# Placement of the last two experts' intermediates and the final gate rows in spare weight-ring tiles

A Trainium2 kernel in Tile, reviewed for correctness before it was run.

## The reference

~~~python
import jax, jax.numpy as jnp
from jax import lax
import numpy as np
D_MODEL = 1024
BATCH = 1
SEQ = 256
DEPTH = 1
GRID_W = 64
CTX_LEN = 256
HGRN_HEADS = 4
HGRN_DK = 128
HGRN_DV = 128
HGRN_W = HGRN_HEADS * HGRN_DK
GLA_HEADS = 4
GLA_DK = 64
GLA_DV = 128
GLA_WK = GLA_HEADS * GLA_DK
GLA_WV = GLA_HEADS * GLA_DV
GLA_GATE_RANK = 16
GLA_GATE_NORMALIZER = 16.0
CHUNK = 64
IN_SIZES = (HGRN_W, HGRN_W, HGRN_W, HGRN_W, HGRN_W,
            GLA_WK, GLA_WK, GLA_WV, GLA_GATE_RANK, GLA_GATE_RANK, GLA_WV,
            D_MODEL, D_MODEL)
IN_DIM = sum(IN_SIZES)
N_EXPERTS = 32
TOP_K = 4
D_EXPERT = 1024
SWIGLU_LIMIT = 7.0
SWIGLU_ALPHA = 1.702
MOE_BLOCK = 256
NORM_EPS = 1e-6
kernel_name = "hybrid_hgrn2_gla_moe_prefix_dit"
def _rms_norm(x, w):
    xf = x.astype(jnp.float32)
    y = xf * lax.rsqrt(jnp.mean(xf * xf, axis=-1, keepdims=True) + NORM_EPS) * w.astype(jnp.float32)
    return y.astype(x.dtype)
def _split_points():
    pts, acc = [], 0
    for s in IN_SIZES[:-1]:
        acc += s
        pts.append(acc)
    return pts
def _heads(t, n_heads):
    b_, l_, w_ = t.shape
    return t.reshape(b_, l_, n_heads, w_ // n_heads).transpose(0, 2, 1, 3)
def _gated_chunk_scan(q, k, v, log_g, s0):
    b_, h_, l_, _ = q.shape
    dv = v.shape[-1]
    n = l_ // CHUNK
    def to_chunks(t):
        return jnp.moveaxis(t.astype(jnp.float32).reshape(b_, h_, n, CHUNK, t.shape[-1]), 2, 0)
    incl = jnp.tril(jnp.ones((CHUNK, CHUNK), dtype=bool))[:, :, None]
    def step(state, inp):
        qc, kc, vc, gc = inp
        cum = jnp.cumsum(gc, axis=2)
        rel = cum[:, :, :, None, :] - cum[:, :, None, :, :]
        decay = jnp.exp(jnp.where(incl, rel, -jnp.inf))
        scores = jnp.einsum('bhid,bhjd,bhijd->bhij', qc, kc, decay)
        o = (jnp.einsum('bhij,bhjv->bhiv', scores, vc)
             + jnp.einsum('bhid,bhdv->bhiv', qc * jnp.exp(cum), state))
        last = cum[:, :, -1:, :]
        k_dec = kc * jnp.exp(last - cum)
        state = jnp.exp(last[:, :, 0, :, None]) * state + jnp.einsum('bhjd,bhjv->bhdv', k_dec, vc)
        return state, o
    s_fin, o = lax.scan(step, s0, (to_chunks(q), to_chunks(k), to_chunks(v), to_chunks(log_g)))
    o = jnp.moveaxis(o, 0, 2).reshape(b_, h_, l_, dv)
    return o, s_fin
def _zero_state(seq):
    q, v = seq[0], seq[3]
    return jnp.zeros((q.shape[0], q.shape[1], q.shape[3], v.shape[3]), jnp.float32)
def _bidir_scan(seq, s0_f, s0_b):
    q, kf, kb, v, gf, gb = seq
    flip = lambda t: jnp.flip(t, axis=2)
    o_f, s_f = _gated_chunk_scan(q, kf, v, gf, s0_f)
    o_b, s_b = _gated_chunk_scan(flip(q), flip(kb), flip(v), flip(gb), s0_b)
    return o_f + flip(o_b), s_f, s_b
def _hgrn2_inputs(q, z_f, z_b, i, lb):
    def gates(z, lb_d):
        z = z.astype(jnp.float32)
        log_f = jnp.log(lb_d + (1.0 - lb_d) * jax.nn.sigmoid(z))
        key = (1.0 - lb_d) * jax.nn.sigmoid(-z)
        return _heads(key, HGRN_HEADS), _heads(log_f, HGRN_HEADS)
    kf, gf = gates(z_f, lb[0])
    kb, gb = gates(z_b, lb[1])
    return (_heads(q, HGRN_HEADS), kf, kb, _heads(i, HGRN_HEADS), gf, gb)
def _gla_inputs(q, k, v, r_f, r_b, gk_w2, gk_b):
    gf = jax.nn.log_sigmoid((r_f @ gk_w2[0] + gk_b[0]).astype(jnp.float32)) / GLA_GATE_NORMALIZER
    gb = jax.nn.log_sigmoid((r_b @ gk_w2[1] + gk_b[1]).astype(jnp.float32)) / GLA_GATE_NORMALIZER
    kh = _heads(k, GLA_HEADS)
    return (_heads(q * (GLA_DK ** -0.5), GLA_HEADS), kh, kh, _heads(v, GLA_HEADS),
            _heads(gf, GLA_HEADS), _heads(gb, GLA_HEADS))
def _head_readout(o, norm_w, gate):
    o = o * lax.rsqrt(jnp.mean(o * o, axis=-1, keepdims=True) + NORM_EPS) * norm_w.astype(jnp.float32)
    b_, h_, l_, dv = o.shape
    o = o.transpose(0, 2, 1, 3).reshape(b_, l_, h_ * dv)
    return (o * jax.nn.silu(gate.astype(jnp.float32))).astype(gate.dtype)
def _hybrid_mixer(h_lat, h_ctx, need_ctx_out, w_in, lb, hgrn_norm_w, gla_gk_w2, gla_gk_b,
                  gla_norm_w, w_up_a, w_up_b, w_o):
    split_at = _split_points()
    def prepare(h):
        (qa, za_f, za_b, ia, oga, qb, kb, vb, rb_f, rb_b, ogb, mga, mgb) = jnp.split(h @ w_in, split_at, axis=-1)
        seq_a = _hgrn2_inputs(qa, za_f, za_b, ia, lb)
        seq_b = _gla_inputs(qb, kb, vb, rb_f, rb_b, gla_gk_w2, gla_gk_b)
        return seq_a, seq_b, (oga, ogb, mga, mgb)
    def merge(o_a, o_b, gates):
        oga, ogb, mga, mgb = gates
        y_a = _head_readout(o_a, hgrn_norm_w, oga) @ w_up_a
        y_b = _head_readout(o_b, gla_norm_w, ogb) @ w_up_b
        return (jax.nn.sigmoid(mga) * y_a + jax.nn.sigmoid(mgb) * y_b) @ w_o
    ctx_a, ctx_b, ctx_gates = prepare(h_ctx)
    oc_a, sa_f, sa_b = _bidir_scan(ctx_a, _zero_state(ctx_a), _zero_state(ctx_a))
    oc_b, sb_f, sb_b = _bidir_scan(ctx_b, _zero_state(ctx_b), _zero_state(ctx_b))
    lat_a, lat_b, lat_gates = prepare(h_lat)
    ol_a, _, _ = _bidir_scan(lat_a, sa_f, sa_b)
    ol_b, _, _ = _bidir_scan(lat_b, sb_f, sb_b)
    out_lat = merge(ol_a, ol_b, lat_gates)
    out_ctx = merge(oc_a, oc_b, ctx_gates) if need_ctx_out else None
    return out_lat, out_ctx
def _moe(xt, w_router, b_router, w_gate, b_gate, w_up, b_up, w_down, b_down):
    t_ = xt.shape[0]
    logits = (xt @ w_router).astype(jnp.float32) + b_router.astype(jnp.float32)
    top_val, top_idx = lax.top_k(logits, TOP_K)
    probs = jax.nn.softmax(top_val, axis=-1)
    n_pairs = t_ * TOP_K
    flat_e = top_idx.reshape(-1)
    flat_tok = jnp.arange(n_pairs, dtype=jnp.int32) // TOP_K
    flat_w = probs.reshape(-1)
    order = jnp.argsort(flat_e)
    e_sorted, tok_sorted, w_sorted = flat_e[order], flat_tok[order], flat_w[order]
    counts = jnp.zeros((N_EXPERTS,), jnp.int32).at[flat_e].add(1)
    padded = (counts + MOE_BLOCK - 1) // MOE_BLOCK * MOE_BLOCK
    padded_end = jnp.cumsum(padded)
    padded_start = padded_end - padded
    start = jnp.cumsum(counts) - counts
    rank = jnp.arange(n_pairs, dtype=jnp.int32) - start[e_sorted]
    dest = padded_start[e_sorted] + rank
    n_blocks = -(-n_pairs // MOE_BLOCK) + N_EXPERTS
    p_len = n_blocks * MOE_BLOCK
    tok_pad = jnp.full((p_len,), t_, jnp.int32).at[dest].set(tok_sorted)
    w_pad = jnp.zeros((p_len,), jnp.float32).at[dest].set(w_sorted)
    block_expert = jnp.minimum(
        jnp.searchsorted(padded_end, jnp.arange(n_blocks, dtype=jnp.int32) * MOE_BLOCK, side='right'),
        N_EXPERTS - 1)
    xt_pad = jnp.concatenate([xt, jnp.zeros((1, xt.shape[1]), xt.dtype)], axis=0)
    def expert_block(args):
        tok_b, e = args
        xb = xt_pad[tok_b]
        g = jnp.minimum(xb @ w_gate[e] + b_gate[e], SWIGLU_LIMIT)
        u = jnp.clip(xb @ w_up[e] + b_up[e], -SWIGLU_LIMIT, SWIGLU_LIMIT)
        act = g * jax.nn.sigmoid(SWIGLU_ALPHA * g) * (u + 1.0)
        return act @ w_down[e] + b_down[e]
    ys = lax.map(expert_block, (tok_pad.reshape(n_blocks, MOE_BLOCK), block_expert))
    ys = ys.reshape(p_len, -1) * w_pad[:, None].astype(ys.dtype)
    return jax.ops.segment_sum(ys, tok_pad, num_segments=t_ + 1)[:t_]
def setup_inputs(seed: int = 0) -> dict:
    key = jax.random.key(seed)
    ks = jax.random.split(key, 27)
    nrm = lambda k, shape, s: jax.random.normal(k, shape, jnp.float32) * s
    gain = lambda k, shape: 1.0 + 0.02 * jax.random.normal(k, shape, jnp.float32)
    D, E, F = D_MODEL, N_EXPERTS, D_EXPERT
    return {
        "x": nrm(ks[0], (BATCH, SEQ, D), 1.0),
        "c": nrm(ks[1], (BATCH, D), 1.0),
        "ctx": nrm(ks[2], (BATCH, CTX_LEN, D), 1.0),
        "c_ctx": nrm(ks[3], (D,), 1.0),
        "w_ada": nrm(ks[4], (DEPTH, D, 6 * D), 0.5 * D ** -0.5),
        "b_ada": nrm(ks[5], (DEPTH, 6 * D), 0.01),
        "g_pre_mix": gain(ks[6], (DEPTH, D)),
        "g_post_mix": gain(ks[7], (DEPTH, D)),
        "g_pre_ffn": gain(ks[8], (DEPTH, D)),
        "g_post_ffn": gain(ks[9], (DEPTH, D)),
        "w_in": nrm(ks[10], (DEPTH, D, IN_DIM), D ** -0.5),
        "hgrn_lb": nrm(ks[11], (DEPTH + 1, 2, HGRN_W), 0.1),
        "hgrn_norm_w": gain(ks[12], (DEPTH, HGRN_DV)),
        "gla_gk_w2": nrm(ks[13], (DEPTH, 2, GLA_GATE_RANK, GLA_WK), GLA_GATE_RANK ** -0.5),
        "gla_gk_b": nrm(ks[14], (DEPTH, 2, GLA_WK), 0.1),
        "gla_norm_w": gain(ks[15], (DEPTH, GLA_DV)),
        "w_up_a": nrm(ks[16], (DEPTH, HGRN_W, D), HGRN_W ** -0.5),
        "w_up_b": nrm(ks[17], (DEPTH, GLA_WV, D), GLA_WV ** -0.5),
        "w_o": nrm(ks[18], (DEPTH, D, D), D ** -0.5),
        "w_router": nrm(ks[19], (DEPTH, D, E), D ** -0.5),
        "b_router": nrm(ks[20], (DEPTH, E), 0.01),
        "w_gate": nrm(ks[21], (DEPTH, E, D, F), D ** -0.5),
        "b_gate": nrm(ks[22], (DEPTH, E, F), 0.01),
        "w_up": nrm(ks[23], (DEPTH, E, D, F), D ** -0.5),
        "b_up": nrm(ks[24], (DEPTH, E, F), 0.01),
        "w_down": nrm(ks[25], (DEPTH, E, F, D), F ** -0.5),
        "b_down": nrm(ks[26], (DEPTH, E, D), 0.01),
    }
def reference(x, c, ctx, c_ctx, w_ada, b_ada, g_pre_mix, g_post_mix, g_pre_ffn, g_post_ffn,
              w_in, hgrn_lb, hgrn_norm_w, gla_gk_w2, gla_gk_b, gla_norm_w, w_up_a, w_up_b, w_o,
              w_router, b_router, w_gate, b_gate, w_up, b_up, w_down, b_down):
    lb_all = jnp.cumsum(jax.nn.softmax(hgrn_lb.astype(jnp.float32), axis=0), axis=0)
    b_, l_, d_ = x.shape
    for layer in range(DEPTH):
        last = layer == DEPTH - 1
        mod = jax.nn.silu(c) @ w_ada[layer] + b_ada[layer]
        sh1, sc1, gt1, sh2, sc2, gt2 = jnp.split(mod[:, None, :], 6, axis=-1)
        cmod = jnp.split(jax.nn.silu(c_ctx) @ w_ada[layer] + b_ada[layer], 6)
        h = _rms_norm(x, g_pre_mix[layer]) * (1.0 + sc1) + sh1
        hc = _rms_norm(ctx, g_pre_mix[layer]) * (1.0 + cmod[1]) + cmod[0]
        mix_l, mix_c = _hybrid_mixer(h, hc, not last, w_in[layer], lb_all[layer], hgrn_norm_w[layer],
                                     gla_gk_w2[layer], gla_gk_b[layer], gla_norm_w[layer],
                                     w_up_a[layer], w_up_b[layer], w_o[layer])
        x = x + gt1 * _rms_norm(mix_l, g_post_mix[layer])
        h2 = _rms_norm(x, g_pre_ffn[layer]) * (1.0 + sc2) + sh2
        ffn = _moe(h2.reshape(b_ * l_, d_), w_router[layer], b_router[layer], w_gate[layer], b_gate[layer],
                   w_up[layer], b_up[layer], w_down[layer], b_down[layer]).reshape(b_, l_, d_)
        x = x + gt2 * _rms_norm(ffn, g_post_ffn[layer])
        if not last:
            ctx = ctx + cmod[2] * _rms_norm(mix_c, g_post_mix[layer])
            hc2 = _rms_norm(ctx, g_pre_ffn[layer]) * (1.0 + cmod[4]) + cmod[3]
            lc = ctx.shape[1]
            ffn_c = _moe(hc2.reshape(b_ * lc, d_), w_router[layer], b_router[layer], w_gate[layer], b_gate[layer],
                         w_up[layer], b_up[layer], w_down[layer], b_down[layer]).reshape(b_, lc, d_)
            ctx = ctx + cmod[5] * _rms_norm(ffn_c, g_post_ffn[layer])
    return x
_drawn_inputs = setup_inputs
def setup_inputs(seed=0):
    import zlib
    import numpy as np
    out = dict(_drawn_inputs(seed))
    spreads = {}
    factors = {'g_post_mix': 4.354,
     'g_post_ffn': 8.0,
     'hgrn_norm_w': 7.767,
     'gla_norm_w': 4.674,
     'b_router': 2.9,
     'b_gate': 8.0,
     'b_up': 8.0,
     'b_down': 8.0}
    for name, (base, spread) in spreads.items():
        noise = np.random.default_rng([zlib.crc32(name.encode()), seed]).standard_normal(out[name].shape)
        drawn = base * np.exp(spread * noise) if base else spread * noise
        out[name] = __import__('jax').numpy.asarray(drawn.astype(out[name].dtype))
    for name, factor in factors.items():
        out[name] = (out[name] * factor).astype(out[name].dtype)
    return out
~~~

## The kernel before

This version deadlocked:

~~~text
DeadlockException: Deadlock detected!
Tile wt_32674 (needed by I-32731, InstTensorCopy from kernel.py::923) is waiting for a slot of tag 'wt' (without tag= or offset=, a tile's tag is its name) of pool 'ring_c' (bufs=4); all of that tag's slots are held by wt_31823, wt_32008, wt_32010, wt_32012.
If the tiles on a line above must be live at the same time, raise bufs= for their tag or give some of them another tag.
  line 1227, in kernel: with _tile.TileContext(nc) as tc:
~~~

Parts that the change does not touch are left out, as marked.

~~~python
from contextlib import ExitStack
import concourse.bass as bass
import concourse.tile as tile
from concourse import mybir
from concourse.masks import make_identity
from concourse._compat import with_exitstack
F32 = mybir.dt.float32
F32R = mybir.dt.float32r
I32 = mybir.dt.int32
BF16 = mybir.dt.bfloat16
U32 = mybir.dt.uint32
AF = mybir.ActivationFunctionType
ALU = mybir.AluOpType
AX = mybir.AxisListType
ENG = mybir.EngineType
PSUM = bass.MemoryType.PSUM
P = 128
D = 1024
KT = D // P
L = 256
T = 512
NB = T // P
EPS = 1e-6
NE = 32
SLOTS = 64
BASE = 32
WIDE = 30
UNIT = 2048
URGENT = 2000
RING_A = 4
RING_B = 8
RING_C = 4
RING_X = 2
RING_D = 3
REST = 12
WARM = 21
# ... lines 37 to 39 left out
CLOCK_N = 2
CLOCK_E = 29
BLOCKS = (0, 2, 1, 3)
C_ZB, C_IA, C_OGA, C_QB, C_VB, C_R, C_OGB, C_MGA, C_MGB = (
# ... lines 44 to 53 left out
):
# ... lines 55 to 66 left out
    const = ctx.enter_context(tc.tile_pool(name="const", bufs=1, side="left"))
    rings = [ctx.enter_context(tc.tile_pool(name="ring_a", bufs=RING_A, side="left"))]
    slots = [0] * RING_A
    scan_ctx = ExitStack()
    scan = scan_ctx.enter_context(tc.tile_pool(name="scan", bufs=1, side="left"))
    mix_ctx, mid_ctx = ExitStack(), ExitStack()
    mix = mix_ctx.enter_context(tc.tile_pool(name="mix", bufs=1, side="right"))
    mid = mid_ctx.enter_context(tc.tile_pool(name="mid", bufs=1, side="right"))
    ps_ctx = ExitStack()
    pb = ps_ctx.enter_context(tc.tile_pool(name="pb", bufs=3, space=PSUM))
    px = ps_ctx.enter_context(tc.tile_pool(name="px", bufs=2, space=PSUM))
    psc = ps_ctx.enter_context(tc.tile_pool(name="psc", bufs=1, space=PSUM))
    po = ps_ctx.enter_context(tc.tile_pool(name="po", bufs=2, space=PSUM))
# ... lines 80 to 86 left out
    def load_more():
        while at["load"] < min(at["done"] + len(slots), at["until"]):
# ... lines 89 to 91 left out
            t = pool.tile([P, UNIT], F32, name="wt")
# ... lines 93 to 96 left out
    def ring(name, n):
        return ctx.enter_context(tc.tile_pool(name=name, bufs=n, side="left", reuse_waits="tile"))
# ... lines 99 to 151 left out
    x_sb = mid.tile([P, 2, D], F32, name="v_a")
    ctx_sb = mid.tile([P, 2, D], F32, name="v_b")
    c_rows, b_rows, rows = (scan.tile([P, 4, P], F32, name=nm, bufs=b)[:n, 0]
# ... lines 155 to 160 left out
    def ada_load(k):
        ada_w[k] = scan.tile([P, UNIT], F32, name=f"sp{k % 2}").rearrange("p (b kt n) -> p b kt n", b=2, kt=KT)
# ... lines 163 to 176 left out
    ones_h = const.tile([P, P], BF16, name="ones_h")
    nc.vector.memset(ones_h, 1.0)
    half = const.tile([P, 8], F32, name="half")
    nc.vector.memset(half, -0.5)
    ident = const.tile([P, P], F32, name="ident")
# ... lines 182 to 184 left out
    cst = scan.tile([P, KT, 32], F32, name="cst")
    nc.gpsimd.memset(cst, 0.0)
    sel2 = const.tile([P, 2], F32, name="sel2")
# ... lines 188 to 190 left out
    warm_to = po.tile([P, 512], F32, name="po")
# ... lines 192 to 197 left out
    def turned(rows_t, n, name, pool):
        ps = px.tile([P, 4, P], F32, name="px")
        tr(ps[:, 0, 0:n], rows_t, n)
        t = pool.tile([P, n], F32, name=name)
        nc.vector.tensor_copy(t, ps[:, 0, 0:n])
        return t
    rs_t = [scan.tile([P, 1], F32, name="rs", bufs=4) for _ in range(4)]
    xn = [scan.tile([P, D], F32, name=nm) for nm in ("kt20", "kt21", "qt0", "qt1")]
    xn_t = [scan.tile([P, KT // 2, T], F32, name=nm) for nm in ("lf", "cum")]
    def norm(i):
        src = tokens[i][0][:, tokens[i][1]]
        ss = scan.tile([P, 1], F32, name="ss", bufs=4)
# ... lines 210 to 218 left out
    def turn(s, p, pool, name):
        pt = turns[s, p] = pool.tile([P, 2, L], F32, name=name)
# ... lines 221 to 231 left out
    csig = scan.tile([P, 16], F32, name="csig")
# ... lines 233 to 254 left out
    a1_b = scan.tile([P, KT], F32, name="a1_b")
# ... lines 256 to 265 left out
    mod = const.tile([P, 48, 2], F32, name="mod")
    mod_k = mod.rearrange("p (b k) s -> p b k s", k=KT)
    a1 = scan.tile([P, KT, 2], F32, name="a1")
    h_hi = [(mix, mid)[s].tile([P, KT, L], F32R, name=f"h_hi{s}") for s in range(2)]
    h_lo = [(mix, mid)[s].tile([P, KT, L], F32R, name=f"h_lo{s}") for s in range(2)]
    first = {}
    def ada_product(k):
        ps = px.tile([P, 512], F32, name="px")
# ... lines 274 to 276 left out
        ar = mix.tile([P, 256], F32, name="ar", bufs=2)
        nc.scalar.copy(ar, ps[:, 0:256])
        return ar
    def modulate(k, ar):
        pc = px.tile([P, 512], F32, name="px")[:, :4].rearrange("p (b s) -> p b s", b=2)
# ... lines 282 to 286 left out
        h = scan.tile([P, 2, L], F32, name="r_t")
# ... lines 288 to 293 left out
    def first_split(k, parts=(512, 0)):
        if k not in first:
            first[k] = [take(f"first{k}", hold=True)] + [mix.tile([P, 1, 1024], F32R, name=nm, bufs=3)[:, 0]
# ... lines 297 to 327 left out
    acc_z = [pb.tile([P, 512], F32, name="pb") for _ in range(3)] + [psc.tile([P, 512], F32, name="psc")]
    acc_q = [po.tile([P, 512], F32, name="po") for _ in range(2)]
# ... lines 330 to 352 left out
    ones = scan.tile([P, P], F32, name="ones")
    nc.vector.memset(ones, 1.0)
    mask_f = scan.tile([P, P], F32, name="mask_f")
    mask_b = scan.tile([P, P], F32, name="mask_b")
# ... lines 357 to 360 left out
    iota_s = const.tile([P, SLOTS], F32, name="iota_s")
# ... lines 362 to 364 left out
    before_h = const.tile([P, P], BF16, name="before_h")
    nc.gpsimd.affine_select(out=before_h, in_=ones_h, pattern=[[1, P]], compare_op=ALU.is_ge, fill=0.0,
                            base=-1, channel_multiplier=-1)
    rmask = scan.tile([P, T], F32, name="rmask")
    nc.vector.memset(rmask, 1.0)
    nc.vector.memset(rmask.rearrange("p (b t) -> p b t", t=P)[:, :, 0:1], 0.0)
    pm = [scan.tile([P, 4, P], F32, name=f"pm{d}") for d in range(2)]
# ... lines 372 to 374 left out
    c_silu = const.tile([P, KT], F32, name="c_silu")
    nc.vector.tensor_copy(c_silu, cst[:, :, 0])
    zero_h = const.tile([P, 1], BF16, name="zero_h")
    nc.vector.memset(zero_h, 0.0)
    one = const.tile([P, 1], F32, name="one")
# ... lines 380 to 383 left out
    def gate_gain(i):
        gc = const.tile([P, KT], F32, name="gc", bufs=2)
# ... lines 386 to 394 left out
    def finish_ada():
        while unfinished:
            j, h, part = unfinished.pop(0)
            pc = px.tile([P, 4, P], F32, name="px")
# ... lines 399 to 402 left out
    def between(key):
        finish_ada()
        for j, h in spread[key]:
            w = take(f"ada{j}{h}")
            part = mix.tile([P, 256], F32, name="ar", bufs=2)
# ... lines 408 to 411 left out
    def split(src):
        kk, n = src.shape[1:]
        pairs = []
        with tc.high_priority(offset=URGENT):
            for k0 in range(0, kk, kk // 2):
                hi, lo = (mix.tile([P, kk // 2, n], F32R, name=nm, bufs=3) for nm in ("whi", "wlo"))
# ... lines 418 to 423 left out
    lmax = scan.tile([P, 8], F32, name="lmax")
    nc.vector.tensor_max(lmax, lbv[:, 0], lbv[:, 1])
    lexp = scan.tile([P, 2, 8], F32, name="lexp")
    nc.vector.tensor_sub(lexp, lbv, lmax.unsqueeze(1).to_broadcast([P, 2, 8]))
    nc.scalar.activation(lexp, lexp, AF.Exp)
    lsum = scan.tile([P, 8], F32, name="lsum")
    nc.vector.tensor_add(lsum, lexp[:, 0], lexp[:, 1])
    nc.vector.reciprocal(lsum, lsum)
    lb = scan.tile([P, 8], F32, name="lb")
    oml = scan.tile([P, 8], F32, name="oml")
    nc.vector.tensor_mul(lb, lexp[:, 0], lsum)
    nc.vector.tensor_scalar(oml, lb, -1.0, 1.0, op0=ALU.mult, op1=ALU.add)
    def proj_t(key, both_streams, evac):
        w = split(take(key))
        n = 2 if both_streams else 1
        for m in range(2):
            ps = pb.tile([P, 512], F32, name="pb")
# ... lines 441 to 448 left out
    def proj_m(key, ntok, evac):
        w = split(take(key))
        for t in range(ntok):
            ps = pb.tile([P, 512], F32, name="pb")
# ... lines 453 to 459 left out
    def decays(d, lf, n, kt, kk, q_t, esc, kscale):
        cum = scan.tile([P, 4, T], F32, name="cum")
# ... lines 462 to 470 left out
        tot = scan.tile([P, 4, NB], F32, name="tot")[:, :n]
        ref = scan.tile([P, 4, NB], F32, name="ref")[:, :n]
        wx = scan.tile([P, 3, n], F32, name="wx")
# ... lines 474 to 496 left out
        qt = scan.tile([P, n, L], F32, name=f"qt{d}" if n == 4 else "qt2")
        nc.scalar.activation(qt, cum[:, :n, 0:L], AF.Exp, scale=-esc)
        nc.scalar.activation(cum[:, :n], cum[:, :n], AF.Exp, scale=esc)
        ws = scan.tile([P, 3, n], F32, name=f"ws{n}{d}")
# ... lines 501 to 510 left out
        qz = scan.tile([P, 2, 2, L], F32, name=("q_a", "qz1")[d])
# ... lines 512 to 517 left out
    q_a = scan.tile([P, 4, L], F32, name="q_a")
    br_a = []
    for d in range(2):
        sp = scan.tile([P, 4, T], F32, name=f"sp{d}")
        lf = scan.tile([P, 4, T], F32, name="lf")
# ... lines 523 to 539 left out
    v_a = mid.tile([P, NB, 512], F32, name="v_a")
    for h in range(2):
        proj_m(f"ia{h}", NB, lambda t, o: nc.scalar.copy(v_a[:, t, h * 256:(h + 1) * 256], o))
    def states(br, n, v):
# ... lines 544 to 546 left out
        for d in range(2):
            kt, _, ws = br[d]
            first, second = (0, 1) if d == 0 else (1, 0)
            def keys_t(b):
                pt = px.tile([P, 4, P], F32, name="px")
                for g in range(n):
                    tr(pt[:, g], kt[:, g, b * P:(b + 1) * P])
                ks = scan.tile([P, 4, P], F32, name="ks", bufs=2)
                nc.scalar.copy(ks[:, :n], pt[:, :n])
                return ks
            def outer(blocks):
                kss = [keys_t(b) for b in blocks]
                p_ = px.tile([P, 4, P], F32, name="px")
# ... lines 560 to 570 left out
            s1 = scan.tile([P, n, P], F32, name=f"s1{d}")
            s2 = scan.tile([P, n, P], F32, name=f"s2{d}")
# ... lines 573 to 575 left out
            t_ = scan.tile([P, n, P], F32, name="ks", bufs=2)
# ... lines 577 to 580 left out
    def outputs(br, n, v, st, b):
        gw = 4 // n
        o = po.tile([P, 4, P], F32, name="po")
        ts_ = slice(b * P, (b + 1) * P)
        for d in range(2):
            kt, qt, _ = br[d]
            sc_ = psc.tile([P, 4, P], F32, name="psc")
# ... lines 588 to 598 left out
    def gates(nm, nw):
        g_ = mid.tile([P, 2, 512], F32, name="og")
        nwb = scan.tile([P, P], F32, name="nw", bufs=2)
# ... lines 602 to 612 left out
    def readout(hl, o, b, gate):
        sq = scan.tile([P, 4, P], F32, name="ks", bufs=2)
        nc.scalar.activation(sq, o, AF.Square)
        ss = scan.tile([P, 4], F32, name="ss4", bufs=2)
        nc.vector.tensor_reduce(ss, sq, axis=AX.X, op=ALU.add)
        rs = scan.tile([P, 4], F32, name="rs4", bufs=2)
        rsqrt_mean(rs, ss, P)
        y = scan.tile([P, 4, P], F32, name="ks", bufs=2)
        nc.vector.tensor_tensor(y, o, rs.unsqueeze(2).to_broadcast([P, 4, P]), op=ALU.mult)
        nc.vector.tensor_tensor(y, y, gate[:, b].rearrange("p (h v) -> p h v", v=P), op=ALU.mult)
        pt = px.tile([P, 4, P], F32, name="px")
# ... lines 624 to 628 left out
    def merge_gate(nm, name):
        dst = mid.tile([P, KT, L], F32, name=name)
# ... lines 631 to 637 left out
    q_b = scan.tile([P, 2, L], F32, name="q_b")
    k_b = scan.tile([P, 2, T], F32, name="k_b")
    proj_t("qkb0", False, lambda m, o: nc.scalar.activation(q_b[:, m], o, AF.Copy, scale=0.125))
    proj_t("qkb1", True, lambda m, o: nc.scalar.copy(k_b[:, m], o))
    w_r = scan.tile([P, KT * 32], F32, name="w_r").rearrange("p (k n) -> p k n", k=KT)
    with tc.issue_after(act_free.ins):
        nc.scalar.dma_start(w_r, w_in[0, :, C_R:C_R + 32].rearrange("(kt p) n -> p kt n", p=P))
    w2 = scan.tile([P, 4, P], F32, name="w2").rearrange("p (d i) n -> p d (i n)", d=2)
# ... lines 646 to 650 left out
    ps = pb.tile([P, 512], F32, name="pb")
# ... lines 652 to 658 left out
    r_t = scan.tile([P, 2, L], F32, name="r_t").rearrange("p s t -> p (s t)")
    nc.scalar.copy(r_t, ps)
    br_b = []
    for d in range(2):
        al = scan.tile([P, 4, T], F32, name="lf")
        ab = scan.tile([P, 4, T], F32, name="cum")
        for g in range(2):
            ps = pb.tile([P, 512], F32, name="pb")
# ... lines 667 to 672 left out
        kt2 = scan.tile([P, 2, T], F32, name=f"kt2{d}")
        br_b.append(decays(d, al, 2, kt2, k_b, q_b, 1.0 / 16.0, None))
    v_b = mid.tile([P, NB, 512], F32, name="v_b")
# ... lines 676 to 678 left out
    y_a = mid.tile([P, 2, 4, L], F32R, name="h_hi1")
# ... lines 680 to 684 left out
    y_b = mid.tile([P, 2, 4, L], F32R, name="h_lo1")
# ... lines 686 to 690 left out
    late = ctx.enter_context(tc.tile_pool(name="late", bufs=1, side="left"))
    ring_x = ring("ring_x", RING_X)
    scratch, x_again = (ring_x.tile([P, UNIT], F32, name="wt") for _ in range(RING_X))
# ... lines 694 to 699 left out
    cb = late.tile([P, NE], F32, name="cb")
    nc.scalar.dma_start(cb, bcast_row(b_router[0], NE))
    brows = []
    for bsrc in (b_gate, b_up):
        brow = mix.tile([P, 2, P], F32, name="ar", bufs=2)
# ... lines 705 to 707 left out
    for nm, brow in zip(("bg", "bu"), brows):
        bt = late.tile([P, 256], F32, name=nm)
        pt = px.tile([P, 4, P], F32, name="px")
# ... lines 711 to 715 left out
    a2 = late.tile([P, KT], F32, name="a2")
# ... lines 717 to 719 left out
    gate_rows(gate_gain(0), lambda: pb.tile([P, 512], F32, name="pb"), gt1)
    pl = psc.tile([P, 4, P], F32, name="psc")
# ... lines 722 to 725 left out
    def logits(pl, src, n):
        pt = px.tile([P, 2, 2, P], F32, name="px")
# ... lines 728 to 730 left out
        tt = mix.tile([P, 2, 2, P], F32, name="tt")
# ... lines 732 to 736 left out
    pl = psc.tile([P, 4, P], F32, name="psc")
    for n in range(4):
        logits(pl, x1, n)
    sx = late.tile([P, 2], F32, name="sx")
    for t in range(2):
        sq = mix.tile([P, D], F32, name="whi", bufs=3)
        nc.scalar.activation(sq, x1[:, t], AF.Square, accum_out=sx[:, t:t + 1])
    lgx = late.tile([P, 2, NE], F32, name="lgx")
    nc.vector.tensor_copy(lgx, pl[:, 0:2, :NE])
    m_hi = mix.tile([P, KT, L], F32R, name="h_hi0")
    m_lo = mix.tile([P, KT, L], F32R, name="h_lo0")
    for i, (mg, y) in enumerate(((mga, y_a), (mgb, y_b))):
        for n in range(2):
            w = split(take(f"up{'ab'[i]}{n}"))
            for m in range(4):
                ps = pb.tile([P, 512], F32, name="pb")
# ... lines 753 to 765 left out
    mo = xn2 = late.tile([P, 2, D], F32, name="xn2")
    sums = late.tile([P, 3, 2, 4], F32, name="sums")
    pl = psc.tile([P, 4, P], F32, name="psc")
    for n in range(4):
        w = split(take(f"wo{n}"))
        nn = slice(n * 256, (n + 1) * 256)
        for t in range(2):
            ps = pb.tile([P, 512], F32, name="pb")
# ... lines 774 to 777 left out
            with tc.high_priority(offset=URGENT):
                nc.vector.tensor_mul(mo[:, t, nn], o, gt1[:, nn])
                sq = mix.tile([P, 256], F32, name="ar", bufs=2)
                nc.scalar.activation(sq, o, AF.Square, accum_out=sums[:, 0, t, n:n + 1])
                sq = mix.tile([P, 256], F32, name="ar", bufs=2)
                nc.scalar.activation(sq, mo[:, t, nn], AF.Square, accum_out=sums[:, 1, t, n:n + 1])
                sq = mix.tile([P, 256], F32, name="ar", bufs=2)
# ... lines 785 to 789 left out
    warm_to = px.tile([P, 512], F32, name="px")
    warm_x = mix.tile([P, 1], BF16, name="warm")
# ... lines 792 to 795 left out
    ssum = late.tile([P, 3, 2], F32, name="ssum")
    nc.vector.tensor_reduce(ssum, sums, axis=AX.X, op=ALU.add)
    rs = const.tile([P, 2], F32, name="rs2", bufs=2)
    rsqrt_mean(rs, ssum[:, 0], D)
    rs2 = const.tile([P, 2], F32, name="rs2", bufs=2)
# ... lines 801 to 808 left out
    lg = late.tile([P, 2, NE], F32, name="lg")
# ... lines 810 to 814 left out
    top = late.tile([P, 2, 8], F32, name="top")
    idx = mix.tile([P, 2, 8], U32, name="idx")
# ... lines 817 to 819 left out
    idf = mix.tile([P, 2, 4], F32, name="idf")
    nc.vector.tensor_copy(idf, idx[:, :, 0:4])
    hit = late.tile([P, 4 * SLOTS], F32, name="s_first").rearrange("p (k e) -> p k e", k=8)
# ... lines 823 to 825 left out
    sel = late.tile([P, 2, NE], BF16, name="sel")
    with nc.allow_low_precision("zeros and ones"):
        nc.vector.tensor_reduce(sel, hit.rearrange("p (t k) e -> p t e k", k=4), axis=AX.X, op=ALU.add)
    pp = psc.tile([P, 4, P], F32, name="psc")
# ... lines 830 to 834 left out
    pos = late.tile([P, 2, NE], F32, name="pos")
    nc.vector.scalar_tensor_tensor(pos, pp[:, 0:2, :NE], 1000.0, sel, op0=ALU.add, op1=ALU.mult)
    nc.vector.tensor_scalar(pos, pos, -1000.0, None, op0=ALU.add)
    s_first = late.tile([P, 4 * SLOTS], F32, name="s_first")[:, :2 * BASE].rearrange("p (t s) -> p t s", t=2)
    for t in range(2):
        nc.vector.tensor_scalar(s_first[:, t], iota_s[:, :BASE], pos[:, t, 0:1], None, op0=ALU.is_equal)
    n_tok = late.tile([1, NE], F32, name="n_tok")
# ... lines 842 to 846 left out
    moe = ctx.enter_context(tc.tile_pool(name="moe", bufs=1, side="right"))
    qa = ctx.enter_context(tc.tile_pool(name="qa", bufs=1, space=PSUM))
    q_ = ctx.enter_context(tc.tile_pool(name="q_", bufs=1, space=PSUM))
    qx = ctx.enter_context(tc.tile_pool(name="qx", bufs=1, space=PSUM))
    qt_ = ctx.enter_context(tc.tile_pool(name="qt_", bufs=1, space=PSUM))
# ... lines 852 to 854 left out
    acc = [[qa.tile([P, 512], F32, name=f"acc{t}{q}") for q in range(2)] for t in range(2)]
    def first(e):
        return SLOTS if e >= WIDE else BASE
    def one_hot(e):
        s = moe.tile([P, 2 * SLOTS], F32, name="oh", bufs=2)[:, :2 * first(e)].rearrange("p (t s) -> p t s", t=2)
# ... lines 860 to 866 left out
    def bank(turn=True):
        at["bank"] ^= turn
        return q_.tile([P, 512], F32, name=f"q{int(at['bank'])}")
    have = {}
    def warm(n):
        to = qx.tile([P, 512], F32, name="qx")
# ... lines 873 to 924 left out
    def turned(v, i, e):
        c = v.shape[1] // P
        q = KT // c
        pt = qt_.tile([P, 4, P], F32, name="qt_")[:, :c]
# ... lines 929 to 934 left out
    def short(dt=F32):
        return moe.tile([P, 512], dt, name="short")
    def y_more(dt=F32):
        return moe.tile([P, 512], dt, name="y_more")
    def gate(g, e):
        turned(g, 0, e)
        nc.vector.tensor_scalar(g, g, 7.0, None, op0=ALU.min)
        sg = short()[:, :g.shape[1]]
        nc.scalar.activation(sg, g, AF.Sigmoid, scale=1.702)
        nc.vector.tensor_mul(g, g, sg)
    def up(dst, u, g, e):
        turned(u, 1, e)
        nc.vector.tensor_scalar(u, u, 7.0, -7.0, op0=ALU.min, op1=ALU.max)
        nc.vector.scalar_tensor_tensor(dst, u, 1.0, g, op0=ALU.add, op1=ALU.mult)
    def turn_slots(s, e):
        ns = s.shape[2]
        pt = qx.tile([P, 512], F32, name="qx").rearrange("p (k s) -> p k s", k=4)
        for t in range(2):
            for q in range(P // ns):
                mm(pt[q * ns:(q + 1) * ns, t], s[:, t], ident, True, True)
        for t in range(2):
            for q in range(P // ns):
                mm(pt[q * ns:(q + 1) * ns, 2, 0:1], s[:, t], wgt[:, t, e:e + 1], t == 0, t == 1)
        return pt
    def slots_first(s, e):
        pt = turn_slots(s, e)
        st = moe.tile([P, 2, P], F32R, name="st")
        nc.scalar.copy(st, pt[:, 0:2])
        ws = moe.tile([P, 1], F32, name="ws")
        nc.vector.tensor_copy(ws, pt[:, 2, 0:1])
        return st, ws
    def down(act, e, wts, ws, dst, between=None):
        n = act.shape[1]
        py = bank(bool(between))
        a = act.rearrange("p (c q s) -> p c q s", c=n // P, q=D // n)
        products(py, lambda k: a[:, k % (n // P), k // (n // P)], "d", e, P * n // D, wts, between, not between)
        hi, lo = dst()
        ws = ws()
        nc.scalar.activation(hi, py, AF.Copy, scale=ws[:, 0:1])
        nc.vector.scalar_tensor_tensor(lo, py, ws[:, 0:1], hi.bitcast(F32), op0=ALU.mult, op1=ALU.subtract)
        return [hi, lo]
    def new_y():
        y = moe.tile([P, 2, 512], F32R, name="y")
        return y[:, 0], y[:, 1]
    def scatter(ys, st):
        for t in range(2):
            for y in ys:
                for q in range(2):
                    r = slice(q * SLOTS, (q + 1) * SLOTS)
                    mm(acc[t][q], st[r, t], y[r], False, True)
    g_more = [moe.tile([P, 512], F32, name=f"g_more{i}") for i in range(2)]
    x_more = moe.tile([P, KT * SLOTS], F32, name="x_more")
    s_more = moe.tile([P, 2, SLOTS], F32, name="s_more")
    st_more = moe.tile([P, 2, P], F32R, name="st_more")
    ws_more = moe.tile([P, 1], F32, name="ws_more")
    def blocks(v, ns):
        return v[:, :KT * ns].rearrange("p (c q s) -> p c q s", q=P // ns, s=ns)
    def gather_rows(s, pg):
        ns = s.shape[2]
        n = D * ns // P
        for t in range(2):
            for j in range(P // ns):
                mm(pg[j * ns:(j + 1) * ns, :n], s[:, t], xn2[:, t, j * n:(j + 1) * n], t == 0, t == 1)
        rows = short()[:, :n]
        nc.scalar.copy(rows, pg[:, :n])
        return rows
    def turn_rows(rows, v):
        c, q, ns = v.shape[1:]
        pt = qt_.tile([P, 4, P], F32, name="qt_")[:, :c]
        for cc in range(c):
            tr(pt[:, cc], rows[:, cc * P:(cc + 1) * P])
        a, b = (z.rearrange("p (q c) -> p c q", q=q).unsqueeze(3).to_broadcast([P, c, q, ns]) for z in (a2, sh2))
        nc.vector.tensor_tensor(v, pt.rearrange("p c (q s) -> p c q s", q=q), a, op=ALU.mult)
        nc.vector.tensor_tensor(v, v, b, op=ALU.add)
        return v
    def slots_more(s, e, st, ws):
        pt = turn_slots(s, e)
        nc.scalar.copy(st, pt[:, 0:2])
        nc.vector.tensor_copy(ws, pt[:, 2, 0:1])
    def step_more(step, e, s, g, wts, st, ws):
        ns = s.shape[2]
        v = blocks(x_more, ns)
        def x_(k):
            return v[:, k % v.shape[1], k // v.shape[1]]
        if step == 0:
            turn_rows(gather_rows(s, bank(False)), v)
            gate(hidden(0, x_, ns, e, wts, lambda: g, "o"), e)
        elif step == 1:
            slots_more(s, e, st, ws)
            up(g, hidden(1, x_, ns, e, wts, short, "o"), g, e)
        else:
            scatter(down(g, e, wts, lambda: ws, lambda: (short(F32R), y_more(F32R))), st)
    def overflow(x_, *steps):
        e = x_.e
        for arm in tc.Switch(x_.tiles, 3, hint=f"o{e}{steps[0]}"):
            if arm:
                ns = SLOTS // 2 * arm
                for step in steps:
                    step_more(step, e, s_more[:, :, :ns], g_more[e % 2][:, :D * ns // P], held, st_more, ws_more)
    def all_the_rest(g):
        v = values(rest, 0, 1, (ENG.Pool,))
        src = dict(g=w_gate, u=w_up, d=w_down)
        buf = moe.tile([P, 2, 512], F32, name="y").rearrange("p a n -> p (a n)")
        def again(ps, x_, nm, e):
            for k in range(KT):
                nc.gpsimd.dma_start(buf, src[nm][0, e, k * P:(k + 1) * P, :])
                for q in range(2):
                    mm(ps[q * SLOTS:(q + 1) * SLOTS], x_(k), buf[:, q * 512:(q + 1) * 512], k == 0, k == KT - 1)
        st, ws = moe.tile([P, 2, P], F32R, name="st"), moe.tile([P, 1], F32, name="ws")
        for arm in tc.Switch(v, 2):
            if arm == 0:
                continue
            for e in range(NE):
                for off in range(first(e) + SLOTS, L, SLOTS):
                    one_hot_more(e, off)
                    for step in range(3):
                        step_more(step, e, s_more, g, again, st, ws)
    def new_xt():
        return moe.tile([P, KT * SLOTS], F32, name="xt", bufs=2)
    ahead = [s_first, gather_rows(s_first, bank(False))]
    warm(2)
    ahead.append(turn_rows(ahead[1], blocks(new_xt(), first(0))))
    bd = moe.tile([P, 2, 512], F32, name="y")[:NE]
    for h in range(2):
        nc.scalar.dma_start(bd[:, h], b_down[0, :, h * 512:(h + 1) * 512])
    more = late.tile([1, NE], I32, name="more")
    more_f = late.tile([1, 2, NE], F32, name="more_f")
    rest = late.tile([1, 1], I32, name="rest")
    nc.vector.tensor_scalar(n_tok[:, WIDE:], n_tok[:, WIDE:], float(first(0) - first(NE - 1)), None, op0=ALU.add)
    for i, n in enumerate((BASE, BASE + SLOTS // 2)):
        nc.vector.tensor_scalar(more_f[:, i], n_tok, float(n), None, op0=ALU.is_gt)
    nc.vector.tensor_add(more, more_f[:, 0], more_f[:, 1])
    nc.vector.tensor_scalar(more_f[:, 0], n_tok, float(BASE + SLOTS), None, op0=ALU.is_gt)
    nc.vector.tensor_reduce(rest, more_f[:, 0], axis=AX.X, op=ALU.max)
    rs2_inv = const.tile([P, 2], F32, name="rs2_inv")
    nc.vector.reciprocal(rs2_inv, rs2)
    gain_ffn = gate_gain(1)
    wgt = late.tile([P, 2, NE], F32, name="lgx")
    wsum = late.tile([P, 2], F32, name="wsum")
    nc.vector.tensor_tensor(wgt, lg, top[:, :, 0:1].to_broadcast([P, 2, NE]), op=ALU.subtract)
    nc.scalar.activation(wgt, wgt, AF.Exp)
    nc.vector.tensor_mul(wgt, wgt, sel)
    nc.vector.tensor_reduce(wsum, wgt, axis=AX.X, op=ALU.add)
    nc.vector.reciprocal(wsum, wsum)
    nc.vector.tensor_tensor(wgt, wgt, wsum.unsqueeze(2).to_broadcast([P, 2, NE]), op=ALU.mult)
    dbg("wgt", wgt)
    wt_t = y_more()[:NE, 0:2 * P].rearrange("p (t n) -> p t n", t=2)
    def turn_weights():
        pt = qt_.tile([P, 4, P], F32, name="qt_")
        for t in range(2):
            tr(pt[:NE, t], wgt[:, t])
        nc.vector.tensor_copy(wt_t, pt[:NE, 0:2])
    def start_acc():
        for t in range(2):
            for h in range(2):
                mm(acc[t][h], wt_t[:, t], bd[:, h], True, True)
    def expect(x_, step):
        if x_:
            tc.switch_hint(x_.tiles, 3, label=f"o{x_.e}{step}")
    class Expert:
        pass
    def new(name):
        return lambda: moe.tile([P, 512 if name == "g" else D * BASE // P], F32, name=name)
    def spare():
        assert at["load"] == len(stream)
        t = rings[slots[at["turn"] % len(slots)]].tile([P, UNIT], F32, name="wt")
        at["turn"] += 1
        return t
    last = None
    for e in range(NE):
        cur = Expert()
        cur.e = e
        cur.s, _, xt = ahead
        def x_(k, xt=xt):
            return xt[:, k % xt.shape[1], k // xt.shape[1]]
        def before_gate():
            cur.tiles = values(more[0:1, e:e + 1], 0, 2)
            expect(cur, 0)
            if last:
                up(last.u, last.u, last.g, last.e)
            else:
                turn_weights()
            one_hot_more(e, first(e))
        cur.g = hidden(0, x_, first(e), e, held, new("g") if e < NE - 1 else lambda: g_last, between=before_gate)
        def after_gate():
            expect(last, 2)
            last.st, last.ws = slots_first(last.s, last.e)
            gate(cur.g, cur.e)
        def after_down():
            expect(cur, 1)
            if last:
                scatter(last.y, last.st)
            else:
                gate(cur.g, cur.e)
            if e < NE - 1:
                ahead.append(gather_rows(ahead[0], qx.tile([P, 512], F32, name="qx")))
            if not last:
                start_acc()
        if e == NE - 1:
            break
        overflow(cur, 0)
        released()
        if last:
            last.y = down(last.u, last.e, held, lambda: last.ws, new_y, between=after_gate)
            overflow(last, 2)
            released()
        ahead = [one_hot(e + 1)]
        xt = new_xt()
        if e == NE - 2:
            last_t, u_wide = spare(), spare()
            gt2, g_last, xt = last_t[:, :D], last_t[:, D:D + 512], last_t[:, D + 512:]
        cur.u = hidden(1, x_, first(e), e, held, new("u") if e < WIDE else lambda: u_wide, between=after_down)
        ahead.append(turn_rows(ahead[1], blocks(xt, first(e + 1))))
        overflow(cur, 1)
        released()
        if e == REST:
            all_the_rest(g_more[1 - e % 2])
        last = cur
    st = late.tile([P, 4 * SLOTS], F32, name="s_first").rearrange("p (t n) -> p t n", t=2)
    ws = const.tile([P, 1], F32, name="ws")
    def after_last_gate():
        after_gate()
        pt = turn_slots(cur.s, e)
        nc.scalar.copy(st, pt[:, 0:2])
        nc.vector.tensor_copy(ws, pt[:, 2, 0:1])
        gate_rows(gain_ffn, lambda: qx.tile([P, 512], F32, name="qx"), gt2, (0,))
    res = spare().rearrange("p (t n) -> p t n", t=2)
    u_last = spare()
    cur.u = hidden(1, x_, first(e), e, held, lambda: u_last, between=after_last_gate)
    def after_up():
        up(cur.u, cur.u, cur.g, cur.e)
        gate_rows(gain_ffn, lambda: qx.tile([P, 512], F32, name="qx"), gt2, (1,))
    last.y = down(last.u, last.e, held, lambda: last.ws, new_y, between=after_up)
    w = [held(f"d{e}{n}") for n in range(4)]
    overflow(last, 2)
    overflow(cur, 0, 1, 2)
    x1 = xn2
    for t in range(2):
        nc.gpsimd.tensor_scalar(x1[:, t], xn2[:, t], rs2_inv[:, t:t + 1], None, op0=ALU.mult)
    ss = const.tile([P, 2, 4], F32, name="ss4")
    rs = const.tile([P, 2], F32, name="rs2", bufs=2)
    a = cur.u.rearrange("p (c q s) -> p c q s", c=4, q=2)
    def add_last(n, y):
        nn = slice(256 * n, 256 * (n + 1))
        sums = [acc[t][n // 2][:, 256 * (n % 2):256 * (n % 2 + 1)] for t in range(2)]
        for t in range(2):
            mm(sums[t], st[:, t], y, False, True)
        sg = short()
        for t in range(2):
            sq = sg[:, 256 * t:256 * (t + 1)]
            nc.scalar.activation(sq, sums[t], AF.Square, accum_out=ss[:, t, n:n + 1])
            nc.vector.tensor_mul(res[:, 1 - t, nn], sums[1 - t], gt2[:, nn])
    ys = y_more()
    before = None
    for i, n in enumerate(BLOCKS):
        ps = bank()
        for k in range(KT):
            r = slice(SLOTS * (k % 2), SLOTS * (k % 2 + 1))
            mm(ps[r, :256], a[:, k % 4, k // 4], w[i][:, k], k < 2, k >= KT - 2)
        y = ys[:, 256 * (i % 2):256 * (i % 2 + 1)]
        nc.scalar.activation(y, ps[:, :256], AF.Copy, scale=ws[:, 0:1])
        if before:
            add_last(*before)
        else:
            scatter(last.y, last.st)
        before = n, y
    add_last(*before)
    nc.vector.tensor_reduce(rs, ss, axis=AX.X, op=ALU.add)
    rsqrt_mean(rs, rs, D)
    for h in range(2):
        for t in range(2):
            hh = slice(512 * h, 512 * (h + 1))
            nc.vector.scalar_tensor_tensor(res[:, t, hh], res[:, t, hh], rs[:, t:t + 1], x1[:, t, hh],
                                           op0=ALU.mult, op1=ALU.add)
            (nc.sync, nc.scalar)[t].dma_start(out[0, t * P:(t + 1) * P, hh], res[:, t, hh])
_INS = ["x", "c", "ctx", "c_ctx", "w_ada", "b_ada", "g_pre_mix", "g_post_mix", "g_pre_ffn", "g_post_ffn",
        "w_in", "hgrn_lb", "hgrn_norm_w", "gla_gk_w2", "gla_gk_b", "gla_norm_w", "w_up_a", "w_up_b", "w_o",
        "w_router", "b_router", "w_gate", "b_gate", "w_up", "b_up", "w_down", "b_down"]
def kernel(**inputs):
    import numpy as _np
    import concourse.bacc as _bacc
    import concourse.tile as _tile
    from concourse import mybir as _mybir
    from concourse.bass_utils import run_bass_kernel_spmd as _run
    nc = _bacc.Bacc("TRN2", target_bir_lowering=False, num_devices=1)
    arrays, args = {}, []
    for name in _INS:
        a = _np.ascontiguousarray(inputs[name])
        arrays[f"in_{name}_dram"] = a
        args.append(nc.dram_tensor(f"in_{name}_dram", a.shape, _mybir.dt.from_np(a.dtype),
                                   kind="ExternalInput").ap())
    args.append(nc.dram_tensor("out_0_dram", (1, 256, 1024), _mybir.dt.float32, kind="ExternalOutput").ap())
    with _tile.TileContext(nc) as tc:
        kernel_body(tc, *args)
    r = _run(nc, [arrays], core_ids=[0])
    return r.results[0]["out_0_dram"]
~~~

## The change

The last two experts take 64 slots each, so their wide intermediates live in weight-ring tiles that the finished stream no longer needs. The change takes one spare tile before expert 30's up-projection and packs into it `u_wide`, `g_last` and the last expert's `xt`. The final gate rows `gt2` move to a tile taken after the loop, where they share space with `u_last`. The tail therefore needs three spare tiles instead of four, and only one of them while expert 30's up weights are still held.

~~~diff
--- before.py
+++ after.py
@@ -1140,10 +1140,10 @@
             released()
         ahead = [one_hot(e + 1)]
         xt = new_xt()
         if e == NE - 2:
-            last_t, u_wide = spare(), spare()
-            gt2, g_last, xt = last_t[:, :D], last_t[:, D:D + 512], last_t[:, D + 512:]
+            last_t = spare()
+            u_wide, g_last, xt = (last_t[:, 512 * i:512 * (i + 1)] for i in range(3))
         cur.u = hidden(1, x_, first(e), e, held, new("u") if e < WIDE else lambda: u_wide, between=after_down)
         ahead.append(turn_rows(ahead[1], blocks(xt, first(e + 1))))
         overflow(cur, 1)
         released()
@@ -1158,9 +1158,10 @@
         nc.scalar.copy(st, pt[:, 0:2])
         nc.vector.tensor_copy(ws, pt[:, 2, 0:1])
         gate_rows(gain_ffn, lambda: qx.tile([P, 512], F32, name="qx"), gt2, (0,))
     res = spare().rearrange("p (t n) -> p t n", t=2)
-    u_last = spare()
+    last_t = spare()
+    u_last, gt2 = last_t[:, :512], last_t[:, 512:512 + D]
     cur.u = hidden(1, x_, first(e), e, held, lambda: u_last, between=after_last_gate)
     def after_up():
         up(cur.u, cur.u, cur.g, cur.e)
         gate_rows(gain_ffn, lambda: qx.tile([P, 512], F32, name="qx"), gt2, (1,))
~~~

## The check

The check is the build for the chip, then a run in the instruction-level simulator with its race detector on. The run must end, and the outputs must be finite and agree with the reference within bounds. The ways it can end:

A. it passes
B. a data race: two accesses to the same memory (SBUF, PSUM or DRAM) that nothing orders, a PSUM bank conflict among them
C. a semaphore race: a wait that different increments can meet, or an increment or clear that is not ordered with a wait and can change what the wait sees
D. deadlock or hang: instructions wait on each other for ever, whether the build finds the cycle, the simulator stops, or the run times out
E. NaN or inf turns up in an output or on the way
F. wrong values: finite, but they differ from the reference by more than the check allows
G. a read of memory that was never written or still holds another tile's data, or an access out of bounds
H. the build refuses the kernel: no space, an operand or instruction that the hardware rules do not allow, or a check of the builder such as low-precision accumulation
I. the chip stops the program with an error

## The review, before the run

**Ring slots (highest risk).** The rings add up to 4 + 8 + 4 + 2 + 3 = 21 slots. `slots` must have at least 20 entries, because `assert at["load"] == len(stream)` held while 20 units were outstanding. A unit is 2048 columns, so each of g, u and d takes 4 units.

At `e == NE - 2`, after `overflow(last, 2)` and `released()`, the units left are u30, g31, u31, d30 and d31. With S loads in all, u30 is S-20 to S-17. Spare j takes the slot of load S+j-21.

- Spare 0 takes the slot of S-21, the last unit of d29. Its readers are `down(29)` and `overflow(29, 2)`, both earlier in the code, so the slot is free.
- Spare 1 takes the slot of S-20, the first unit of u30. That unit stays held until `overflow(cur, 1)`, which follows the copy into `u_wide`.

This explains the old report. Loads come in groups S-3-4k to S-4k, so u30 is the last unit of one group and the first three of the next. That fits ids 31823 and 32008/32010/32012. The waiter was `u_wide` as spare 1.

In the new version `u_wide` is in spare 0, so its copy waits only for d29. `res` (S-20) and the second `last_t` (S-19) are taken after expert 31's gate product. By then `overflow(30, 1)` has read u30 for the last time, so ring_c has four free slots for two tiles. No loads remain. At the end g31, u31, d30 and d31 hold 16 slots; three spares make 19 of 21. The order of first writes (second `last_t`, then `res`) does not matter with four free slots.

**Layout of the first tile.** The slices are [0:512], [512:1024] and [1024:1536] of 2048.
- `u_wide` needs 1024·64/128 = 512 columns.
- `g_last` needs 512.
- `blocks(xt, 64)` needs 8·64 = 512.

The slices are disjoint. `u_wide` lives until `down(last.u, ...)`, `g_last` until `after_up`, and `xt` until `hidden(1, ...)` of expert 31. One tile covers all three lifetimes.

**Layout of the second tile.** `u_last` is [0:512] and `gt2` is [512:1536], 1024 columns as `gt2[:, nn]` needs. `cur.u.rearrange(..., c=4, q=2)` gives s = 64. `gt2` is written by halves `(0,)` and `(1,)` and read only in `add_last`, later. The unused tails of both tiles are never read.

**Name binding.** `after_last_gate` closes over `gt2` before its assignment, but it runs only inside the later `hidden` call. The generator is unpacked at once, so rebinding `last_t` does not disturb the earlier slices. No shown use of `gt2` lies between its old and new assignments.

**Wide expert 30.** Its g tile has 512 columns and `new_xt()` has 512. `down` with n = 512 gives c = 4, q = 2, 64 slots, the same form as overflow arm 2. `turn_slots` repeats the 64 slots over both halves, which `scatter` expects. `n_tok[:, WIDE:]` is lowered by 32, so the overflow thresholds become 64, 96 and 128. These match `first(e)` and `first(e) + SLOTS`.

**Overflow state.** `one_hot_more(31, ...)` rewrites `s_more` after expert 30's step 1 has read it. Step 2 takes only the slot count from `s`, and its data from `st_more`, `ws_more` and `g_more[0]`. Expert 31 uses `g_more[1]` and runs after it.

**PSUM and races.** The change touches no bank. The moved writes go to disjoint SBUF ranges, and Tile orders each against its readers and the slot's former user.

**Least trusted place.** The slot order and the bodies of `hidden` and `gate_rows` are not shown. If the rotation differs from the one derived, spare 0 could wait on a held slot. The old version also stopped before simulation, so its tail values have no evidence behind them.

Chances: A 0.81, B 0.03, C 0.01, D 0.06, E 0.01, F 0.04, G 0.02, H 0.01, I 0.01.

Forecast: A.

## The result

The version passed the check.

## Why

**Ring slots.** The old run points at this place. It stopped with "Tile wt_32674 (needed by I-32731, InstTensorCopy from kernel.py::923) is waiting for a slot of tag 'wt'", all four slots of `ring_c` held.

In the old code `last_t, u_wide = spare(), spare()` made `u_wide` the second spare. Its first write belongs to `hidden(1, ...)` of expert 30. The old `last_t` is first written later, by `turn_rows`. The holders' last reader, if they are expert 30's up units, is `overflow(cur, 1)`, which stands after that write. So the waiter came first in code order and needed a slot that only later code would give back.

The counting supports this. At `e == NE - 2`, once `released()` has followed the down product of expert 29, u30, g31, u31, d30 and d31 remain: 20 units. With 21 slots in rotation, spare 0 falls on the slot of d29's last unit, which is finished. Spare 1 falls on u30's first unit, which is still held.

The change puts `u_wide` in spare 0: `u_wide, g_last, xt = (last_t[:, 512 * i:512 * (i + 1)] for i in range(3))`. The pass agrees. Had spare 0 also lain in the full `ring_c`, with the same units held, the same write should have waited again.

The two later spares are taken after `overflow(cur, 1)` of expert 30 and after expert 31's gate product. U30 is finished by then, and no loads remain to compete: `assert at["load"] == len(stream)`. Taking a second spare inside the trip for a value written before `overflow(cur, 1)` is, by this count, the slip behind the old run's stop.

**First shared tile.** Each part needs 512 columns: 1024 · 64 / 128 for `u_wide`, 512 for `g_last`, and 8 · 64 for `blocks(xt, 64)`. The slices end at 1536 of 2048. All three can be live around expert 31's products, so overlapping slices would have mixed their values (not run).

**Second shared tile.** `u_last, gt2 = last_t[:, :512], last_t[:, 512:512 + D]` gives columns 0 to 511 and 512 to 1535. `cur.u` is read through `a` in the final block loop, while `gt2` is read in `add_last`. The two are live together, so starting `gt2` at column 0 would have overwritten or been overwritten by the up result (not run). Both halves of `gt2` are written, by `(0,)` and `(1,)`, before the first `add_last`.

**Names.** `after_last_gate` and `after_up` name `gt2`, but are called only inside `hidden` and `down`, after the assignment. Tuple unpacking consumes the generator at once, so the later `last_t = spare()` cannot move the first three slices. `x_` keeps expert 30's input through its default `xt=xt`, although `xt` is rebound before `hidden(1, x_, ...)`.

**Order on memory.** The change moves only SBUF tiles. Tile's tracking orders each write against its readers and each slot's former user. No PSUM tile or manual semaphore is touched.

**Not settled.** The report does not name the matrix of the four holders, nor say that the waiter is `u_wide`; `u_last` is also first written inside a `hidden` call. The rotation count points to `u_wide` and u30. A run with only the slot move, or only the `gt2` move, was not run, so whether `gt2` had to leave the first tile for any reason but space is open. `gt2`, `u_wide`, `g_last` and `xt` together need 2560 columns, more than the 2048 of one unit.

## On a chip

A simulator pass leaves open the run time on a chip and how closely the chip's numbers follow the simulator's; nothing shown measures either. The Trainium skill's page "ScalarE: Activation LUTs" says that functions such as Sigmoid come from splines fitted to a per-function error budget, and whether the simulator uses the same tables is not shown.

## The review in hindsight

The forecast was right. The deciding step was the slot count: "Spare 1 takes the slot of S-20, the first unit of u30", against spare 0 on "the last unit of d29". It gave the likely cause of the old deadlock and why moving `u_wide` to the first spare removes it, and it placed the waiting copy before `overflow(cur, 1)` in code order. The column sums and the check on `gt2`'s binding closed the other real suspicions.

One inference was stronger than its evidence. "That fits ids 31823 and 32008/32010/32012" rests on loads falling in groups that split each matrix one unit and three. By the same rule g31, u31 and d30 split in the same way, so the split suggests four units of one matrix but does not by itself pick out u30. The rotation count does that work, and it assumes 21 slots. "ring_c has four free slots for two tiles" builds on the same assumption. The review did name the slot order as its least trusted place.

## What to carry to other kernels

When finished ring slots are lent out as scratch, count which load last used each slot, and find that load's last reader in code order. If that reader stands after the scratch tile's first write, the build can deadlock, as the old version did. Packing several values into one early tile and taking the rest later can cure it. Then check that the slices are disjoint, fit the unit, and stay valid until the last reader of any of them.
